# A change to a kernel

A Trainium2 kernel in raw Bass. Each change is traced through the code before it is run; then its result is given, and at the end why.

## The inputs

From the reference program:

~~~python
D_MODEL = 2048
BATCH = 1
SEQ = 256
DEPTH = 1
CHUNK = 64
H_A = 8
DK_A = 128
DV_A = 128
D_A = H_A * DK_A
H_B = 8
DH_B = 128
D_B = H_B * DH_B
N_PAST_CHUNKS = 8
BAND = N_PAST_CHUNKS + 1
REL_FUTURE = CHUNK - 1
REL_PAST = 2 * CHUNK - 1
N_REL = REL_FUTURE + REL_PAST + 1
D_FF = -(-8 * D_MODEL // (3 * 256)) * 256
N_IN = 4 * D_A + 3 * D_B + 2 * D_MODEL
EPS = 1e-6
HEAD_DIM = 128
MIX_WIDTH = D_MODEL
NSA_HEADS = MIX_WIDTH // 2 // HEAD_DIM
NSA_KV_GROUPS = 2
NSA_HPG = NSA_HEADS // NSA_KV_GROUPS
MOBA_HEADS = MIX_WIDTH // 2 // HEAD_DIM
CMP_LEN = 32
CMP_STRIDE = 16
CMP_HIDDEN = HEAD_DIM
SEL_LEN = 64
SEL_TOPK = 16
WINDOW = 512
MOBA_BLOCK = 256
MOBA_TOPK = 3
D_FF_2 = 4 * D_MODEL
ROPE_THETA = 10000.0
NSA_Q_CHUNK = 64
MOBA_Q_CHUNK = 16
NSA_Q_W = NSA_HEADS * HEAD_DIM
NSA_KV_W = NSA_KV_GROUPS * HEAD_DIM
NSA_GATE_W = 3 * NSA_HEADS
MOBA_W = MOBA_HEADS * HEAD_DIM
IN_WIDTHS = (NSA_Q_W,) + (NSA_KV_W,) * 6 + (NSA_GATE_W, MOBA_W, MOBA_W, MOBA_W)
def setup_inputs(seed=0):
    out = dict(first_inputs(seed))
    for name, value in second_inputs(seed + 1).items():
        if name != "x":
            out[name + "_2"] = value
    return out
def setup_inputs(seed=0):
    import zlib
    import numpy as np
    out = dict(_drawn_inputs(seed))
    spreads = {}
    factors = {'b_gate': 8.0,
     'norm_mix': 5.456,
     'norm_ffn': 15.317,
     'hgrn_lb_logits': 2.867,
     'hgrn_out_gain': 7.875,
     'q_gain': 8.0,
     'k_gain': 8.0,
     'rel_bias': 22.733,
     'b_ada_2': 12.529,
     'pre_norm_mix_2': 47.143,
     'post_norm_mix_2': 200.0,
     'cmp_k_pos_2': 64.0,
     'cmp_v_pos_2': 165.602,
     'pre_norm_ffn_2': 200.0,
     'post_norm_ffn_2': 200.0,
     'cmp_k_w1_2': 4.017,
     'cmp_k_w2_2': 4.114,
     'cmp_v_w1_2': 3.511,
     'cmp_v_w2_2': 2.873}
    for name, (base, spread) in spreads.items():
        noise = np.random.default_rng([zlib.crc32(name.encode()), seed]).standard_normal(out[name].shape)
        drawn = base * np.exp(spread * noise) if base else spread * noise
        out[name] = __import__('jax').numpy.asarray(drawn.astype(out[name].dtype))
    for name, factor in factors.items():
        out[name] = (out[name] * factor).astype(out[name].dtype)
    return out
~~~

## The kernel

This version passes the check below. Parts that the changes do not touch are left out, as marked.

~~~python
from contextlib import ExitStack
import numpy as np
import concourse.bass as bass
from concourse import mybir
F32 = mybir.dt.float32
F32R = mybir.dt.float32r
U8 = mybir.dt.uint8
ACT = mybir.ActivationFunctionType
ALU = mybir.AluOpType
AX = mybir.AxisListType
ds = bass.ds
P = 128
T = 256
TT = T // P
D = 2048
KT = D // P
H = 8
# ... lines 18 to 31 left out
KU = 2
GCOL = 512
UW = KU * GCOL
NRAW = 4
NSPLIT = 4
GT = GCOL // P
# ... lines 38 to 46 left out
CONST = {}
# ... lines 48 to 54 left out
N_PAIRED = 7
EXT = 384
# ... lines 57 to 82 left out
PHASES = {}
def plan():
    v = g = 0
    for name, groups, units in (
            ("f", 2, 8), ("q", 2, 8), ("i", 2, 8), ("g", 2, 8), ("qb", 2, 8), ("kb", 2, 8), ("vb", 2, 8),
            ("gate_a", 4, 8), ("proj_a", 4, 4), ("gate_b", 4, 8), ("proj_b", 4, 4), ("out", 4, 8), ("ffn1", 66, 4),
            ("cmp_kv", 1, 8), ("qn", 2, 8), ("selwin", 2, 8), ("moba", 6, 8), ("wo", 8, 4), ("ffn2", 48, 4)):
        PHASES[name] = (v, g)
# ... lines 91 to 102 left out
class Place:
    def __init__(self):
        self.u = self.v = self.g = self.a = self.j = 0
        self.ou = self.ov = self.og = self.oa = 0
        self.at, self.ada, self.looping = 0, (), False
    def phase(self, name):
        self.at, self.ada = 0, ADA[name]
    def follows(self):
        self.at += 1
        return self.at - 1 in self.ada
    def past(self):
        self.u += 1
        self.j = (self.j + 1) % 8
        self.a += self.j == 0
        return self.j == 0
    def enter(self, i, u, v, g, a=0):
        self.ou, self.ov, self.og, self.oa, self.looping = i * u, i * v, i * g, i * a, True
    def leave(self, n, u, v, g, a=0):
        self.ou = self.ov = self.og = self.oa = 0
# ... lines 122 to 126 left out
def build(nc, A, out, scratch):
    with ExitStack() as ctx:
        def sb(name, shape, dt=F32):
            return ctx.enter_context(nc.sbuf_tensor(name, shape, dt))
        sems = {}
        def S(name):
            if name not in sems:
                sems[name] = ctx.enter_context(nc.semaphore(name))
            return sems[name]
# ... lines 136 to 138 left out
        whi = sb("whi", [P, NSPLIT, UW], F32R)
        wlo = sb("wlo", [P, NSPLIT, UW], F32R)
        hHL = sb("hHL", [P, 2, KT, T], F32R)
        hH, hL = hHL[:, 0], hHL[:, 1]
        yH = sb("yH", [P, H, T], F32R)
        yL = sb("yL", [P, H, T], F32R)
# ... lines 145 to 161 left out
        acc = ctx.enter_context(nc.psum_tensor("acc", [P, 2, 2 * GCOL], F32))
        W = ctx.enter_context(nc.psum_tensor("W", [P, 4, 512], F32))
        Wf = W[:].rearrange("p a b -> p (a b)")
        def blk(i, n=1):
            return arena[:, i * BLK:int((i + n) * BLK)]
        def tiles(ap, t=T):
            return ap.rearrange("p (k t) -> p k t", t=t)
# ... lines 169 to 194 left out
        TH = H * P
# ... lines 196 to 208 left out
        def odd(ap, t):
            at = TH + P - 1 if t else 1
# ... lines 211 to 213 left out
        def tokens(ap):
            return ap.rearrange("p (t n) -> p t n", t=TT)
        def cols(ap, c):
            return ap[:, :, c * GCOL:(c + 1) * GCOL]
        X = tokens(blk(2, 2))
        gtmp = blk(4, 0.5)
        gt2 = tokens(gtmp)
        act32 = blk(5)
        junk = blk(6).rearrange("p (c t n) -> p c t n", c=2, t=TT)
        O = tokens(blk(0, 2))
        OB = tokens(blk(8, 2))
# ... lines 225 to 236 stand in the diff
        vwin = arena[:, 2560:3072].rearrange("p (t n) -> p t n", t=TT)
        cx = blk(9)
        cxp = [y[:].rearrange("p a b -> p (a b)")[:, 0:60 * CMP_LEN].rearrange("p (l e c) -> p l e c", e=2, c=30)
               for y in (yH, yL)]
        hidP = W[0:60, 3, 0:256].rearrange("p (k n) -> p k n", k=2)
        hidS = W[:, 3, 256:316].rearrange("p (k c) -> p k c", k=2)
# ... lines 243 to 296 left out
        def mask_of(kind, t, head):
# ... lines 298 to 301 left out
            at = CONST["causal"]
# ... lines 303 to 305 left out
        def _(sp):
            pl = Place()
            def load(src, shape=None, split=True):
# ... lines 309 to 311 left out
                dst = raw[:, s].rearrange("p (k n) -> p k n", k=shape or KU)
# ... lines 313 to 320 left out
            def group(w, c0, units, k0=0):
                for u in range(units):
                    load(wv[w][:, k0 + u * KU:k0 + (u + 1) * KU, c0:c0 + GCOL])
# ... lines 324 to 330 left out
            for u in range(8):
                src = A["xT"].rearrange("(k p) t -> p k t", p=P)[:, KU * u:KU * (u + 1)]
# ... lines 333 to 373 left out
            def ffn1(i, down):
                pl.phase("ffn1" if down else "ffn1_first")
                for half in range(2):
                    for u in range(8):
                        load(wv["w_ffn_in"][:, u * KU:(u + 1) * KU, ds(i * GCOL + half * D_FF1, GCOL)])
                if down:
                    for g in range(4):
                        for u in range(2):
                            load(wv["w_ffn_out"][:, ds(i * GT + (u * KU - GT), KU), g * GCOL:(g + 1) * GCOL])
# ... lines 383 to 417 left out
            def down(i):
# ... lines 419 to 440 left out
        def _(pool):
            def gate_bias(n):
                src = bass.AP(A["b_gate"].tensor, n * GCOL, [[0, P], [1, GCOL]])
# ... lines 444 to 459 left out
            src = bass.AP(scratch.tensor, 0, [[1, P], [EXT, H], [1, T]])
# ... lines 461 to 490 left out
        def _(act):
            pl = Place()
            def hi():
                s, v = pl.u % NRAW, pl.v % NSPLIT
                act.wait_ge(landed[s], 16 * (pl.u // NRAW + 1) + pl.ou * (16 // NRAW))
                if pl.v >= NSPLIT:
                    act.wait_ge(S("w_used"), pl.v + pl.ov - NSPLIT + 1)
                act.activation(whi[:, v], raw[:, s], ACT.Copy).then_inc(S("w_hi"), 1)
                pl.u += 1
                pl.v += 1
                if pl.follows():
                    pl.past()
            def group(units=8, hooks={}, begin=0):
                for u in range(begin, units):
                    hi()
                    if u in hooks:
                        hooks[u]()
                pl.g += 1
# ... lines 509 to 513 left out
            SQUARED = {1: 0, 2: 4, 3: 8, 5: 11}
            def token_square(k, c, src, tiles=TT):
                at = SQUARED[k] + c
# ... lines 517 to 575 left out
            def q_copy(i):
                def run():
                    act.wait_ge(S("fq_turn"), 2 + i + 1)
                    src = acc[:, i].rearrange("p (h t s) -> p t h s", h=GT, t=TT)
# ... lines 580 to 587 left out
            def level_exp(l):
                def run():
                    act.wait_ge(S("c_diff"), l)
                    k, q = dec[:, 0:TH], dec[:, TH:2 * TH]
                    src = q if l < N_PAIRED else Cb[:, TH:2 * TH]
# ... lines 593 to 639 left out
            def head_square(k):
                def run():
                    src = (ob, qb, kb)[k]
# ... lines 643 to 681 left out
            def att(n, n0, n1):
                if n0 <= n - 3 < n1 and jobs[n - 3][7]:
                    kind, q, k, vs, y, head, fst, lst, gt = jobs[n - 3]
                    act.wait_ge(S("att_pv"), n - 3 + 1)
                    src = W[:, 3, (head % 2) * T:(head % 2 + 1) * T].rearrange("p (j t) -> p j t", t=P)
# ... lines 687 to 762 left out
            def hi_x1(c):
                def run():
                    act.wait_ge(S("w_used"), PHASES["out"][0] + 24 + 2 * c + 2)
# ... lines 766 to 782 left out
            G1 = PHASES["ffn1"][1]
            def ffn_sig(g, vpos):
                act.wait_ge(S("w_used"), vpos)
                a = tokens(acc[:, g % 2])
                for t in range(TT):
                    ins = act.activation(gt2[:, t], a[:, t], ACT.Sigmoid, scale=rs[:, 1, t:t + 1])
                ins.then_inc(S("ff_sig"), 1)
# ... lines 790 to 805 stand in the diff
                for _ in range(4):
                    hi()
                if down:
                    for _ in range(8):
                        hi()
                pl.g += 6 if down else 2
            ffn1(4, False, 0)
            with act.Fori(0, 10) as i:
                pl.enter(i, 32, 24, 6, 1)
# ... lines 815 to 821 stand in the diff
            root_table()
            for c, ahead in enumerate((0, 2, 1, 1)):
                for _ in range(ahead):
                    hi()
                act.wait_ge(S("ff_sum"), 40 + c + 1)
                token_square(2, c, X, TT if c < 3 else 1)
# ... lines 828 to 830 left out
            act.activation(wgh, wg, ACT.Copy).then_inc(S("wg_hi"), 1)
            def values(g, v, dst):
                def run():
                    act.wait_ge(S("w_used"), v)
                    act.activation(dst, tokens(acc[:, g % 2])[:, :, T:], ACT.Copy).then_inc(S("kv_in"), 1)
                return run
            def headed(e, g, dst, width=1024):
                def run():
                    act.wait_ge(S("rope_turn"), e + 1)
                    act.activation(dst, acc[:, g % 2, 0:width], ACT.Copy).then_inc(S("headed"), 1)
# ... lines 841 to 844 left out
            def row_copy(n):
                def run():
                    act.wait_ge(S("row_mm"), n + 1)
                    act.activation(rowT, W[0:KT, 2, 0:P], ACT.Copy).then_inc(S("row_sb"), 1)
                return run
            group(hooks={3: values(gg, v2 + 8, roped[0][:, :, T:]), 6: headed(0, gg, blk(0, 0.5)), 7: row_copy(0)})
            def x_hi(kind):
                def run():
                    act.wait_ge(S("cx"), kind + 1)
                    src = cx[:, kind * 1024:kind * 1024 + 960].rearrange("p (l c) -> p l c", c=30)
                    act.activation(cxp[kind][:, :, 0], src, ACT.Copy).then_inc(S("cx_hi"), 1)
# ... lines 856 to 862 left out
            def gates_rows():
                act.wait_ge(S("gates_mm"), 1)
                act.activation(gateT, W[0:2 * N_GATE, 2, 0:T], ACT.Copy).then_inc(S("gates_rows"), 1)
# ... lines 866 to 961 left out
            half_square(1)
            half_root(4, 0, 2)
            half_root(3, 1, 3)
            hi()
            mixed_squares(1)
            half_root(4, 1, 4)
# ... lines 968 to 994 stand in the diff
                    act.wait_ge(S("f2_act"), 2 * n)
                first_part(n, 0)
                for _ in range(4):
                    hi()
                pl.g += 2
            def second(n, downs, last=False):
                if not downs:
                    pl.phase("ffn2")
                for _ in range(4):
                    hi()
                act.wait_ge(S("w_used"), pl.v + pl.ov - 4)
                act.wait_ge(S("f2_act"), 2 * n + 1)
# ... lines 1007 to 1034 left out
            for c, ahead in enumerate((4, 2, 0)):
                for _ in range(ahead):
                    hi()
                act.wait_ge(S("f2_sum"), 28 + c + 1)
# ... lines 1039 to 1048 left out
        def _(pe):
            pl = Place()
            def mm(o, l, r, start, stop):
                return pe.matmul(o, l, r, start=start, stop=stop, skip_group_check=True)
            def group(units, xh, xl, free, k0=0, ready=None, mid=None, hooks={}, a=None):
                for name, value in free:
                    pe.wait_ge(S(name), value)
                a = acc[:, pl.g % 2] if a is None else a
                for u in range(units):
                    if ready:
                        ready(u)
                    v = pl.v % NSPLIT
                    def products(x, w, start, stop):
                        for k in range(KU):
                            kt = k0 + u * KU + k
                            first = start and u == 0 and k == 0
                            last = stop and u == units - 1 and k == KU - 1
                            wt = w[:, v, k * GCOL:(k + 1) * GCOL]
                            for t in range(TT):
                                ins = mm(a[:, t * GCOL:(t + 1) * GCOL], x[:, kt, t * P:(t + 1) * P], wt, first, last)
                        return ins
                    pe.wait_ge(S("w_hi"), pl.v + pl.ov + 1)
                    products(xh, whi, True, False)
                    if mid:
                        mid(u)
                    products(xl, whi, False, False)
                    pe.wait_ge(S("unit_done"), pl.u + pl.ou + 1)
                    products(xh, wlo, False, True).then_inc(S("w_used"), 1)
                    pl.u += 1
                    pl.v += 1
                    if pl.follows():
                        pl.past()
# ... lines 1081 to 1110 stand in the diff
                a = acc[:, pl.g % 2] if a is None else a
                for t in range(TT):
                    for u in range(units):
                        v = (pl.v + u) % NSPLIT
                        def products(x, w, start, stop):
                            for k in range(KU):
                                kt = u * KU + k
                                first = start and u == 0 and k == 0
                                last = stop and u == units - 1 and k == KU - 1
                                ins = mm(a[:, t * GCOL:(t + 1) * GCOL], x[:, kt, t * P:(t + 1) * P],
                                         w[:, v, k * GCOL:(k + 1) * GCOL], first, last)
                            return ins
                        if t == 0:
                            if ready:
                                ready(u)
                            pe.wait_ge(S("w_hi"), pl.v + u + 1)
                        products(xh, whi, True, False)
                        products(xl, whi, False, False)
                        if t == 0:
                            pe.wait_ge(S("unit_done"), pl.u + u + 1)
                        products(xh, wlo, False, True).then_inc(S("w_used") if t else S("first_half"), 1)
# ... lines 1132 to 1139 left out
            def turn(src, ps, sem):
                for m in range(GT):
                    for t in range(TT):
                        ins = pe.transpose(ps[:, m * T + t * P:m * T + (t + 1) * P], src[:, t, m * P:(m + 1) * P], ident)
                ins.then_inc(S(sem), 1)
            def row_turn(n, a):
                def run():
                    pe.wait_ge(S("row_cols"), n + 1)
                    pe.transpose(W[0:KT, 2, 0:P], modA[:, a], ident).then_inc(S("row_mm"), 1)
# ... lines 1149 to 1175 left out
            def level(l):
                def run():
                    if l == 0:
                        pe.wait_ge(S("first_level"), 4)
                        pe.wait_ge(S("q_in"), 2)
                        for t in range(TT):
                            for h in range(H):
                                at = (t * H + h) * P
# ... lines 1184 to 1313 left out
            def pair_ready(first):
                def run(u):
                    pe.wait_ge(S("pair_lo"), first + u + 1)
# ... lines 1317 to 1337 left out
            def turn_x1(c):
                pe.wait_ge(S("x1"), c + 1)
                if c == 0:
                    pe.wait_ge(S("m_lo"), 4)
                if c:
                    pe.wait_ge(S("h_ready"), c)
                turn(cols(X, c), turned, "h_turn")
            pl.phase("out")
# ... lines 1346 to 1354 stand in the diff
                      mid=None if down else h_ready(1, "h_lo"), hooks=hooks)
                group(8, hH, hL, free[1:2])
                if down:
                    down1(n, (("ff_g", n + 1), ("ff_act", n + 1)))
# ... lines 1359 to 1370 stand in the diff
            pl.leave(9, 32, 24, 6, 1)
            down1(11, (("ff_sum", 39), ("ff_sum", 40)), last=True)
            later = modulated(2, 2, 2, acc[:, (PHASES["cmp_kv"][1] + 1) % 2], ("ff_sum", (41, 44, 44, 44)), (0, 2, 8))
            def rope_turn(e, g, heads=GT):
                def run():
                    pe.wait_ge(S("roped"), e + 1)
                    for m in range(heads):
                        for t in range(TT):
                            ins = pe.transpose(acc[:, g % 2, m * T + t * P:m * T + (t + 1) * P],
# ... lines 1380 to 1387 left out
            def cmp_unit(kind, u):
                def run():
                    if u == 0:
                        pe.wait_ge(S("cx_lo"), kind + 1)
                    pe.wait_ge(S("unit_done"), pl.u + 1)
# ... lines 1393 to 1398 left out
                    ins.then_inc(S("w_used"), 1)
# ... lines 1400 to 1455 left out
            for i, at in enumerate(((2, 3), (0, 2, 3), (0, 2, 3), (0, 2, 3))):
                hooks = {}
                for u in at:
                    hooks[u] = slot(n, N_N, N_M)
                    n += 1
                group(4, yH, yL, frees[i:i + 1], ready=pair_ready(4), hooks=hooks)
            assert n == N_M + 3
            frees = (("wo_in", 3), ("wo_in", 4), ("o_sum", 1), ("o_sum", 2))
            pl.phase("wo")
            for i in range(3):
# ... lines 1466 to 1474 stand in the diff
                    group(4, hH if last else yH, hL if last else yL, free[g], hooks=hooks.get(g, {}), a=DOWN[g])
                if last:
# ... lines 1477 to 1491 stand in the diff
            for n in range(1, 8):
                ffn2(n)
            down2(8, ((("f2_sum", 25),), (("f2_sum", 26), ("row_sb", 2)), (("f2_sum", 27),), (("f2_sum", 28),)),
                  {0: {0: row_turn(1, 3)}}, last=True)
        @block.vector
        def _(dve):
# ... lines 1498 to 1503 left out
            def lo(n=1):
                for _ in range(n):
                    s, v = pl.u % NRAW, pl.v % NSPLIT
                    dve.wait_ge(S("w_hi"), pl.v + pl.ov + 1)
                    dve.tensor_tensor(wlo[:, v], raw[:, s], whi[:, v].bitcast(F32), ALU.subtract)\
                       .then_inc(S("unit_done"), 1)
                    pl.u += 1
                    pl.v += 1
                    if pl.follows():
                        ada_unit()
            def ada_unit():
                s = pl.u % NRAW
                dve.wait_ge(landed[s], 16 * (pl.u // NRAW + 1) + pl.ou * (16 // NRAW))
                n = pl.a * 8 + pl.j
                o = stage[:, pl.j:pl.j + 1] if pl.looping else part[:, n:n + 1]
                dve.tensor_tensor_reduce(raw[:, s], raw[:, s], crow[:, pl.j % 2 * UW:(pl.j % 2 + 1) * UW], 1.0, 0.0,
                                         ALU.mult, ALU.add, o).then_inc(S("unit_done"), 1)
                if pl.looping and pl.j == 7:
                    dve.wait_ge(S("unit_done"), pl.u + pl.ou + 1)
                    dve.tensor_copy(part[:, ds((pl.a + pl.oa) * 8, 8)], stage[:]).then_inc(S("staged"), 1)
                pl.past()
            def modulation(n, c0, c1, staged):
                dve.wait_ge(S("unit_done"), pl.u)
# ... lines 1527 to 1534 left out
            def group(units=8, hooks={}, begin=0):
                for u in range(begin, units):
                    lo()
                    if u in hooks:
                        hooks[u]()
                pl.g += 1
            def token_total(k):
                dve.wait_ge(S("nm_sq"), 4 * k)
                dve.tensor_reduce(tot, ssq[:].rearrange("p c t -> p t c"), AX.X, ALU.add).then_inc(S("nm_tot"), 1)
# ... lines 1544 to 1547 left out
            def h_low(index, h32, c):
                dve.wait_ge(S("h_hi"), 4 * (index - 1) + c + 1)
                q = slice(4 * c, 4 * c + 4)
                dve.tensor_tensor(hL[:, q], h32[:, q], hH[:, q].bitcast(F32), ALU.subtract).then_inc(S("h_lo"), 1)
# ... lines 1552 to 1681 left out
            def take(l):
# ... lines 1683 to 1686 left out
                for t in range(TT):
                    if l:
                        dims = [[P, H], [2 * b, P // (2 * b)], [1, b]]
                        at = t * b
                        dst = strided(ST, TH + P - 1, [[P, H], [-2 * b, P // (2 * b)], [-1, b]]) if t else strided(ST, b, dims)
                        mask = strided(lmask[:, (l + 1) * P:(l + 2) * P], at, [[0, H]] + dims[1:])
                    else:
                        dims = [[P, H], [1, P]]
                        at = t * TH
                        dst = by_tile(ST, t)
# ... lines 1697 to 1833 left out
            def by_gate_b(i):
                def run():
                    g, m = cols(sgb, i), cols(M, i)
                    dve.wait_ge(S("gate_in"), i + 5)
                    dve.wait_ge(S("w_used"), PHASES["proj_b"][0] + 4 * (i + 1))
                    dve.tensor_tensor(g, g, tokens(acc[:, (PHASES["proj_b"][1] + i) % 2]), ALU.mult).then_inc(S("pb_in"), 1)
                    dve.wait_ge(S("pb_in"), i + 1)
                    dve.wait_ge(S("pa_in"), i + 1)
                    dve.tensor_tensor(m, m, g, ALU.add).then_inc(S("merged"), 1)
# ... lines 1843 to 1851 left out
            def merged_low(c):
                q = slice(4 * c, 4 * c + 4)
                dve.wait_ge(S("m_hi"), c + 1)
                dve.tensor_tensor(hL[:, q], tiles(turned), hH[:, q].bitcast(F32), ALU.subtract).then_inc(S("m_lo"), 1)
# ... lines 1856 to 1859 left out
            def add_x(i):
                def run():
                    if i == 0:
                        dve.wait_ge(S("x_again"), 16)
                    dve.wait_ge(S("w_used"), PHASES["out"][0] + 8 * (i + 1))
                    x = cols(X, i)
                    dve.tensor_tensor(x, x, tokens(acc[:, (PHASES["out"][1] + i) % 2]), ALU.add).then_inc(S("x1"), 1)
# ... lines 1867 to 1886 left out
            lo()
            add_x(3)()
            lo()
            h_low(1, mT, 3)
            token_total(1)
            lo(2)
# ... lines 1893 to 1899 stand in the diff
                x = cols(X, g)
                dve.tensor_tensor(x, x, tokens(acc[:, (PHASES["ffn1"][1] + g) % 2]), ALU.add).then_inc(S("ff_sum"), 1)
            def ffn1(n, begin, before, down):
                here = lambda: pl.v + pl.ov
# ... lines 1904 to 1928 stand in the diff
                if not down:
                    pl.phase("ffn1")
# ... lines 1931 to 1943 stand in the diff
            with dve.Fori(0, 9) as i:
# ... lines 1945 to 1952 stand in the diff
            lo(2)
            add_down(0, 11, pl.v - 4)
            lo(2)
            add_down(1, 11, pl.v - 4)
            modulation(15, 0, 60, 9)
            scaled(0, "pre_mix", 16, 1.0)
# ... lines 1959 to 1965 left out
            last = cols(X, 3)[:, 1]
# ... lines 1967 to 1970 left out
            dve.tensor_tensor(wgl, wg, wgh.bitcast(F32), ALU.subtract).then_inc(S("wg_lo"), 1)
            def rotated(e, g, v, heads=GT):
                def run():
                    dve.wait_ge(S("w_used"), v)
# ... lines 1975 to 1987 left out
                    dve.tensor_tensor(r, r, w, ALU.add).then_inc(S("roped"), 1)
                return run
            def blocks(kind):
                def run():
                    dve.wait_ge(S("headed"), 1)
                    base = arena[:, 0:1]
                    src = bass.AP(base.tensor, base.offset + kind * 2 * T,
# ... lines 1995 to 1998 left out
                    dve.tensor_tensor(o, src, pos, ALU.add).then_inc(S("cx"), 1)
                return run
            def blocks_low(kind):
                def run():
                    src = cx[:, kind * 1024:kind * 1024 + 960].rearrange("p (l c) -> p l c", c=30)
# ... lines 2004 to 2007 left out
            def hidden_rows():
                dve.wait_ge(S("w_used"), PHASES["selwin"][0] + 16)
# ... lines 2010 to 2058 left out
            def wo_add(i):
                def run():
                    dve.wait_ge(S("wo_in"), i + 1)
                    dve.wait_ge(S("w_used"), PHASES["wo"][0] + 16 + 4 * (i + 1))
                    o = cols(O, i)
                    dve.tensor_tensor(o, o, tokens(acc[:, (PHASES["wo"][1] + i) % 2]), ALU.add).then_inc(S("o_sum"), 1)
                return run
            def by_row(c, summed, rows):
                def run():
# ... lines 2068 to 2070 left out
                    dve.tensor_tensor(cols(OB, c), cols(O, c), r, ALU.mult).then_inc(S("by_row"), 1)
# ... lines 2072 to 2081 left out
            def half_sum(t):
                dve.wait_ge(S("w_used") if t else S("first_half"), used if t else 4)
                o = cols(O, 3)[:, t]
                dve.tensor_tensor(o, o, tokens(acc[:, (PHASES["wo"][1] + 3) % 2])[:, t], ALU.add).then_inc(S("o_half"), 1)
                dve.wait_ge(S("o_half"), t + 1)
                dve.tensor_tensor(cols(OB, 3)[:, t], o, rowB[:, 3 * GCOL:4 * GCOL], ALU.mult).then_inc(S("by_row"), 1)
            def half_total(t):
                dve.tensor_reduce(tot[:, t:t + 1], ssq[:, :, t], AX.X, ALU.add).then_inc(S("half_tot"), 1)
            def half_rstd(k, t, n, sem="half_rs"):
                dve.wait_ge(S("half_root"), n)
                return dve.reciprocal(rs[:, k, t:t + 1], rs[:, k, t:t + 1]).then_inc(S(sem), 1)
            def mix(t):
                dve.wait_ge(S("by_row"), 3 + t + 1)
                for c in range(4):
                    x = cols(X, c)[:, t]
                    dve.scalar_tensor_tensor(out=x, in0=cols(OB, c)[:, t], scalar=rs[:, 3, t:t + 1], in1=x,
                                             op0=ALU.mult, op1=ALU.add).then_inc(S("x_mix"), 1)
# ... lines 2099 to 2113 left out
            mix(1)
            dve.wait_ge(S("mix_sq"), 8)
            half_total(1)
            half_rstd(4, 1, 4, "rs_in")
            lo(1)
# ... lines 2119 to 2138 stand in the diff
                    dve.wait_ge(S("f2_sum"), (n - 1) * 4 + g)
                else:
                    dve.wait_ge(S("zeroed"), 3)
                o = cols(O, g)
                dve.tensor_tensor(o, o, tokens(DOWN[g]), ALU.add).then_inc(S("f2_sum"), 1)
            def ffn2(n, begin, before, down, last=False):
# ... lines 2145 to 2168 stand in the diff
            ffn2(0, 5, False, False)
            ffn2(1, 4, False, True)
            with dve.Fori(0, 2) as i:
                pl.enter(i, 72, 64, 12, 1)
                for r in (2, 3):
                    ffn2(i * 2 + r, 0, True, True)
            pl.leave(2, 72, 64, 12, 1)
            ffn2(6, 0, True, True)
            ffn2(7, 0, True, True, last=True)
# ... lines 2178 to 2190 left out
            dve.wait_ge(S("f2_sum"), 31)
            last_acc = tokens(DOWN[3])
            last_row = rowB[:, 3 * GCOL:4 * GCOL]
            for t in range(TT):
                dve.wait_ge(S("w_used") if t else S("first_half"), pl.v if t else 8)
                o, by = cols(O, 3)[:, t], cols(OB, 3)[:, t]
                dve.tensor_tensor(o, o, last_acc[:, t], ALU.add).then_inc(S("o_half"), 1)
                dve.wait_ge(S("o_half"), 2 + t + 1)
                dve.tensor_tensor(by, o, last_row, ALU.mult).then_inc(S("by_row"), 1)
                dve.wait_ge(S("nm_sq"), 14)
                dve.wait_ge(S("half_sq"), 2 + t + 1)
                dve.tensor_reduce(tot[:, t:t + 1], ssq[:, :, t], AX.X, ALU.add).then_inc(S("half_tot"), 1)
# ... lines 2203 to 2206 left out
                for c in range(4):
                    x = cols(X, c)[:, t]
                    dve.scalar_tensor_tensor(out=x, in0=cols(OB, c)[:, t], scalar=rs[:, 5, t:t + 1], in1=x,
                                             op0=ALU.mult, op1=ALU.add).then_inc(S("x_done"), 1)
_RAW = ["w_in", "w_proj_a", "w_proj_b", "w_out", "w_ffn_in", "w_ffn_out", "w_in_2", "cmp_k_w1_2",
        "cmp_k_w2_2", "cmp_v_w1_2", "cmp_v_w2_2", "w_o_2", "w_up_2", "w_down_2"]
def kernel(**inputs):
# ... lines 2214 to 2232 left out
    A = {n: nc.dram_tensor(f"in_{n}", a.shape, mybir.dt.from_np(a.dtype), kind="ExternalInput").ap()
         for n, a in arrays.items()}
    out = nc.dram_tensor("out", (T, D), F32, kind="ExternalOutput").ap()
    scratch = nc.dram_tensor("bias_ext", (H, EXT), F32, kind="Internal").ap()
# ... lines 2237 to 2239 left out
~~~

## The check

Each version is built for the chip and then run in the instruction-level simulator with its race detector on. The run must end, and the outputs must be finite and agree with the reference within bounds. A version can fail by a data race, a semaphore race, a deadlock, NaN or inf, wrong values, a read of memory that it has not written, or a refusal by the build. The simulator fills memory that was never written with NaN and refuses most reads of bytes that still belong to an earlier tile.

## Change 1, to the kernel above

~~~diff
--- before.py
+++ after.py
@@ -225,12 +225,10 @@
         rowB = blk(7)
         h32 = tiles(blk(4, 2))
         turned = Wf[:, 0:2 * GCOL]
-        UP = [W[:], acc[:].rearrange("p a (b n) -> p (a b) n", n=GCOL)]
-        DOWN = [Wf[:, 0:2 * GCOL], Wf[:, 2 * GCOL:], acc[:, 0], acc[:, 1]]
-        def act_turned(n, h):
-            if isinstance(n, int) and n == 1:
-                return tiles(acc[:, (PHASES["ffn2"][1] + h) % 2])
-            return tiles(act32[:, h * 1024:(h + 1) * 1024])
+        UP = [acc[:, (PHASES["ffn2"][1] + h) % 2] for h in range(2)]
+        DOWN = [Wf[:, 0:2 * GCOL], Wf[:, 2 * GCOL:], UP[0], UP[1]]
+        gated_turned = act32[:, 1024:2048]
+        act_turned = [blk(10)[:, h * 1024:(h + 1) * 1024] for h in range(2)]
         kvc = tiles(blk(0, 0.5))
         ksel, kwin = tiles(arena[:, 1024:1536]), tiles(arena[:, 1536:2048])
         vsel = arena[:, 2048:2560].rearrange("p (t n) -> p t n", t=TT)
@@ -790,16 +788,16 @@
             def ffn1(begin, down, n):
                 if down:
                     pl.phase("ffn1")
-                    hi(); hi(); hi(); hi()
+                    for _ in range(9):
+                        hi()
                     act.wait_ge(S("ff_turn"), n)
-                    act.wait_ge(S("w_used"), pl.v + pl.ov - 4)
-                    act.activation(yH[:, 0:GT], tiles(turned), ACT.Copy).then_inc(S("ff_hi"), 1)
-                    hi(); hi(); hi(); hi()
+                    act.wait_ge(S("w_used"), pl.v + pl.ov - 9)
+                    act.activation(yH[:, 0:GT], tiles(gated_turned), ACT.Copy).then_inc(S("ff_hi"), 1)
+                    for _ in range(3):
+                        hi()
                 else:
-                    for _ in range(begin, 8):
+                    for _ in range(begin, 12):
                         hi()
-                for _ in range(4):
-                    hi()
                 if not down:
                     act.wait_ge(S("rs_in"), 1)
                 ffn_sig(pl.g, pl.v + pl.ov - 4)
@@ -815,7 +813,7 @@
                 ffn1(0, True, i + 1)
             pl.leave(10, 32, 24, 6, 1)
             act.wait_ge(S("ff_turn"), 11)
-            act.activation(yH[:, GT:], tiles(turned), ACT.Copy).then_inc(S("ff_hi"), 1)
+            act.activation(yH[:, GT:], tiles(gated_turned), ACT.Copy).then_inc(S("ff_hi"), 1)
             for _ in range(8):
                 hi()
             pl.g += 4
@@ -968,27 +966,24 @@
             hi()
             modulated(3, 48)
             def turned_hi(n, h, dst):
-                if isinstance(n, int) and n == 1:
-                    act.wait_ge(S("f2_turn"), h + 1)
-                else:
-                    act.wait_ge(S("f2_act"), 2 * n - 1 + h)
-                act.activation(dst[:, 4 * h:4 * h + 4], act_turned(n, h), ACT.Copy).then_inc(S("f2_hi"), 1)
+                act.wait_ge(S("f2_turn"), 2 * n - 1 + h)
+                act.activation(dst[:, 4 * h:4 * h + 4], tiles(act_turned[h]), ACT.Copy).then_inc(S("f2_hi"), 1)
             def first_part(n, h):
-                if isinstance(n, int) and n == 0:
-                    act.activation(gtmp, acc[:, (pl.g + h) % 2], ACT.Relu).then_inc(S("f2_relu"), 1)
-                else:
-                    act.activation(tiles(gtmp), UP[h][:, :, T:], ACT.Copy).then_inc(S("f2_relu"), 1)
+                act.activation(gtmp, UP[h], ACT.Relu).then_inc(S("f2_relu"), 1)
             def up(begin, n, prev):
                 for u in range(begin, 4):
                     hi()
                 if prev:
                     act.wait_ge(S("w_used"), pl.v + pl.ov - 4)
                     turned_hi(n, 0, yH)
-                for _ in range(3 - max(0, begin - 4)):
+                behind = 3 if prev and not begin else 8 - max(4, begin)
+                if prev and begin:
+                    behind = 7
+                for _ in range(behind):
                     hi()
                 if prev:
                     turned_hi(n, 1, yH)
-                for _ in range(5):
+                for _ in range(12 - max(4, begin) - behind):
                     hi()
                 act.wait_ge(S("w_used"), pl.v + pl.ov - 4)
                 if prev:
@@ -1081,30 +1076,6 @@
                     if u in hooks:
                         hooks[u]()
                 pl.g += 1
-            def turned_group(units, o, free, hooks={}):
-                for name, value in free:
-                    pe.wait_ge(S(name), value)
-                for u in range(units):
-                    v = pl.v % NSPLIT
-                    pe.wait_ge(S("w_hi"), pl.v + pl.ov + 1)
-                    for k in range(KU):
-                        for c in range(GT):
-                            mm(o[:, c].rearrange("p (e t) -> p e t", e=2),
-                               whi[:, v, k * GCOL + c * P:k * GCOL + (c + 1) * P], hHL[:, :, u * KU + k],
-                               u == 0 and k == 0, False)
-                    pe.wait_ge(S("unit_done"), pl.u + pl.ou + 1)
-                    for k in range(KU):
-                        for c in range(GT):
-                            ins = mm(o[:, c, 0:T], wlo[:, v, k * GCOL + c * P:k * GCOL + (c + 1) * P], hH[:, u * KU + k],
-                                     False, u == units - 1 and k == KU - 1)
-                    ins.then_inc(S("w_used"), 1)
-                    pl.u += 1
-                    pl.v += 1
-                    if pl.follows():
-                        pl.past()
-                    if u in hooks:
-                        hooks[u]()
-                pl.g += 1
             def halved_group(units, xh, xl, free, ready=None, a=None):
                 for name, value in free:
                     pe.wait_ge(S(name), value)
@@ -1346,9 +1317,6 @@
             for i in range(4):
                 hooks = {3: lambda: turn_x1(i - 1)} if i else {1: turn_merged(3)}
                 group(8, hH, hL, (("pb_in", 3 + i) if i < 2 else ("x1", i - 1),), ready=merged_ready, hooks=hooks)
-            def turn_act(n):
-                pe.wait_ge(S("ff_act"), n)
-                turn(tokens(act32[:, 0:1024]), turned, "ff_turn")
             def ffn1(n, free, down, hooks={}):
                 pl.phase("ffn1" if down else "ffn1_first")
                 group(8, hH, hL, free[0:1], ready=None if down else h_ready(1, "h_hi"),
@@ -1359,12 +1327,10 @@
             def down1(n, free, last=False):
                 pe.wait_ge(S("ff_lo"), n)
                 for g in range(4):
-                    if g == 2 and not last:
-                        turn_act(n + 1)
                     group(2, yH, yL, free[g:g + 1] if g < 2 else (("ff_sum", (n - 1) * 4 + g - 1),),
                           k0=GT if last else 0)
             ffn1(0, (("x1", 3), ("x1", 4)), False, hooks={1: lambda: turn_x1(3)})
-            ffn1(1, (("ff_g", 1), ("ff_act", 1)), True, hooks={1: lambda: turn_act(1)})
+            ffn1(1, (("ff_g", 1), ("ff_act", 1)), True)
             with pe.Fori(0, 9) as i:
                 pl.enter(i, 32, 24, 6, 1)
                 ffn1(i + 2, (("ff_sum", i * 4 + 3), ("ff_sum", i * 4 + 4)), True)
@@ -1466,9 +1432,6 @@
                 group(4, hH, hL, frees[i:i + 1], ready=pair_ready(8))
             halved_group(4, hH, hL, frees[3:4], ready=pair_ready(8))
             later3 = modulated(3, 4, 3, acc[:, (PHASES["ffn2"][1] + 1) % 2], ("x_mix", (5, 6, 7, 8)), (14, 8, 8))
-            def turn_first(h):
-                pe.wait_ge(S("f2_act"), 1 + h)
-                turn(tokens(act32[:, h * 1024:(h + 1) * 1024]), acc[:, (PHASES["ffn2"][1] + h) % 2], "f2_turn")
             def down2(n, free, hooks={}, last=False):
                 pe.wait_ge(S("f2_lo"), 2 * n)
                 for g in range(3 if last else 4):
@@ -1477,15 +1440,11 @@
                     halved_group(4, hH, hL, free[3], a=DOWN[3])
             def ffn2(n):
                 pl.phase("ffn2")
-                if n > 1:
-                    first, second = (("f2_sum", 4 * n - 6),), (("f2_sum", 4 * n - 4),)
-                else:
-                    first, second = (), (("f2_act", 2), ("f2_lo", 2))
-                hooks = {1: lambda: turn_first(0), 4: lambda: turn_first(1)} if n == 1 else {}
-                turned_group(8, UP[0], first, hooks=hooks)
-                turned_group(8, UP[1], second)
-                w_free, acc_free = (("f2_act", 2 * n + 1),), (("f2_act", 2 * n + 2),)
-                down2(n, (w_free, w_free, acc_free, acc_free))
+                first, second = ("f2_sum", 4 * n - 5) if n > 1 else ("f2_relu", 1), ("f2_sum", 4 * n - 4) if n > 1 else ("f2_relu", 2)
+                group(8, hH, hL, (first,), a=UP[0])
+                group(8, hH, hL, (second,), a=UP[1])
+                down2(n, ((("f2_sum", 4 * n - 7),) if n > 1 else (), (("f2_sum", 4 * n - 6),) if n > 1 else (),
+                          (("f2_relu", 2 * n + 1),), (("f2_relu", 2 * n + 2),)))
             pl.phase("ffn2_first")
             group(8, hH, hL, (("o_sum", 3),), ready=mod_ready(3, "h_mod_hi"), mid=mod_ready(3, "h_mod_lo"), hooks=later3)
             group(8, hH, hL, (("o_half", 2),))
@@ -1893,7 +1852,20 @@
             token_rstd(1)
             def product_low(n, q=slice(0, GT)):
                 dve.wait_ge(S("ff_hi"), n)
-                dve.tensor_tensor(yL[:, q], tiles(turned), yH[:, q].bitcast(F32), ALU.subtract).then_inc(S("ff_lo"), 1)
+                dve.tensor_tensor(yL[:, q], tiles(gated_turned), yH[:, q].bitcast(F32), ALU.subtract).then_inc(S("ff_lo"), 1)
+            def block_turns(src, dst, at, n, sem):
+                for i in range(at, at + n):
+                    a, j = i // 4, i % 4
+                    tok, feat = slice(32 * a, 32 * a + 32), slice(32 * j, 32 * j + 32)
+                    x = tokens(src)[tok].rearrange("p t (m f) -> p t m f", f=P)[:, :, :, feat]
+                    o = tiles(dst)[feat].rearrange("p m (t c) -> p t m c", c=P)[:, :, :, tok]
+                    ins = dve.transpose(o, x)
+                if at + n == 16:
+                    ins.then_inc(S(sem), 1)
+            def gated_turns(at, units, each):
+                for u in range(units):
+                    lo()
+                    block_turns(act32[:, 0:1024], gated_turned, at + each * u, each, "ff_turn")
             def add_down(g, n, v):
                 dve.wait_ge(S("w_used"), v)
                 dve.wait_ge(S("ff_sum"), (n - 1) * 4 + g) if not isinstance(n, int) or (n - 1) * 4 + g > 0 else None
@@ -1904,25 +1876,26 @@
                 if down and not begin:
                     pl.phase("ffn1")
                 if before:
-                    lo(2)
+                    gated_turns(8, 2, 1)
                     add_down(2, n - 1, here() - 4)
-                    lo(2)
+                    gated_turns(10, 2, 1)
                     add_down(3, n - 1, here() - 4)
+                    gated_turns(12, 4, 1)
+                    lo()
                     product_low(n)
-                    lo(4)
+                    lo(3)
+                elif down:
+                    gated_turns(0, 4, 4)
+                    lo()
+                    product_low(n)
+                    lo(3)
                 else:
-                    if down:
-                        lo(4 - begin)
-                        product_low(n)
-                        lo(4)
-                    else:
-                        lo(8 - begin)
+                    lo(12 - begin)
                 def gated(dst, a, sem):
                     for t in range(TT):
                         ins = dve.scalar_tensor_tensor(out=dst[:, t], in0=tokens(a)[:, t], scalar=rs[:, 1, t:t + 1],
                                                        in1=gt2[:, t], op0=ALU.mult, op1=ALU.mult)
                     ins.then_inc(S(sem), 1)
-                lo(4)
                 dve.wait_ge(S("ff_sig"), n + 1)
                 gated(gt2, acc[:, PHASES["ffn1"][1] % 2], "ff_g")
                 lo(4)
@@ -1931,13 +1904,12 @@
                 lo(4)
                 dve.wait_ge(S("w_used"), here() - 4)
                 dve.wait_ge(S("ff_g"), n + 1)
+                gated(tokens(act32[:, 0:1024]), acc[:, (PHASES["ffn1"][1] + 1) % 2], "ff_act")
+                dve.wait_ge(S("ff_act"), n + 1)
                 if down:
-                    dve.wait_ge(S("ff_turn"), n)
-                gated(tokens(act32[:, 0:1024]), acc[:, (PHASES["ffn1"][1] + 1) % 2], "ff_act")
-                if down:
-                    lo(2)
+                    gated_turns(0, 2, 2)
                     add_down(0, n, here() - 4)
-                    lo(2)
+                    gated_turns(4, 2, 2)
                     add_down(1, n, here() - 4)
             ffn1(0, 6, False, False)
             ffn1(1, 4, False, True)
@@ -1945,8 +1917,10 @@
                 pl.enter(i, 32, 24, 6, 1)
                 ffn1(i + 2, 0, True, True)
             pl.leave(9, 32, 24, 6, 1)
+            block_turns(act32[:, 0:1024], gated_turned, 8, 8, "ff_turn")
+            lo()
             product_low(11, slice(GT, 2 * GT))
-            lo(2)
+            lo()
             add_down(2, 10, pl.v - 4)
             lo(2)
             add_down(3, 10, pl.v - 4)
@@ -2119,20 +2093,18 @@
             dve.wait_ge(S("rs_in"), 3)
             dve.wait_ge(S("x_mix"), 8)
             modulated(4, 3, 2, 48, acc[:, (PHASES["ffn2"][1] + 1) % 2])
-            def square(i, n, turned):
+            def square(i, n):
                 dve.wait_ge(S("f2_relu"), 2 * n + i + 1)
-                o = act32[:, i * 1024:(i + 1) * 1024]
-                if turned:
-                    dve.tensor_tensor(tiles(o), UP[i][:, :, 0:T], tiles(gtmp), ALU.add).then_inc(S("f2_lin"), 1)
-                    dve.wait_ge(S("f2_lin"), 2 * n + i - 1)
-                    dve.scalar_tensor_tensor(out=o, in0=o, scalar=0.0, in1=o, op0=ALU.max, op1=ALU.mult)\
-                       .then_inc(S("f2_act"), 1)
-                else:
-                    dve.tensor_tensor(o, gtmp, gtmp, ALU.mult).then_inc(S("f2_act"), 1)
+                dve.tensor_tensor(act32[:, i * 1024:(i + 1) * 1024], gtmp, gtmp, ALU.mult).then_inc(S("f2_act"), 1)
+                dve.wait_ge(S("f2_act"), 2 * n + i + 1)
+            def square_turns(h, at, units, each):
+                for u in range(units):
+                    lo()
+                    block_turns(act32[:, h * 1024:(h + 1) * 1024], act_turned[h], at + each * u, each, "f2_turn")
             def square_low(n, h, lo=yL, hi=yH):
                 q = slice(4 * h, 4 * h + 4)
                 dve.wait_ge(S("f2_hi"), 2 * n - 1 + h)
-                dve.tensor_tensor(lo[:, q], act_turned(n, h), hi[:, q].bitcast(F32), ALU.subtract).then_inc(S("f2_lo"), 1)
+                dve.tensor_tensor(lo[:, q], tiles(act_turned[h]), hi[:, q].bitcast(F32), ALU.subtract).then_inc(S("f2_lo"), 1)
             def add_down2(g, n, v):
                 dve.wait_ge(S("w_used"), v)
                 if not isinstance(n, int) or (n - 1) * 4 + g > 0:
@@ -2145,24 +2117,34 @@
                 here = lambda: pl.v + pl.ov
                 if down and not begin:
                     pl.phase("ffn2")
-                lo(max(0, 4 - begin))
                 if before:
+                    square_turns(1, 12, 4, 1)
                     add_down2(3, n - 1, here() - 4)
-                if down:
                     square_low(n, 0)
-                lo(3 - max(0, begin - 4))
-                if down:
+                    lo(3)
                     square_low(n, 1)
-                lo(5)
-                square(0, n, down)
-                lo(4)
+                    lo(5)
+                elif down:
+                    square_low(n, 0)
+                    square_turns(1, 0, 4, 2)
+                    square_turns(1, 8, 2, 4)
+                    lo()
+                    square_low(n, 1)
+                    lo()
+                else:
+                    lo(12 - begin)
+                square(0, n)
+                square_turns(0, 0, 4, 2)
                 if not down:
                     pl.phase("ffn2")
-                lo(4)
-                square(1, n, down)
+                square_turns(0, 8, 4, 2)
+                square(1, n)
                 if down:
                     for g in range(3):
-                        lo(4)
+                        if last:
+                            square_turns(1, 8 * g, 4, 2) if g < 2 else lo(4)
+                        else:
+                            square_turns(1, 4 * g, 4, 1)
                         add_down2(g, n, here() - 4)
                         if last and g < 2:
                             square_low(n + 1, g, hL, hH)
~~~

### Trace

1. Hunks in order.
- UP becomes the two acc halves (banks 0-1 and 2-3 of acc). DOWN[2:] becomes UP. gated_turned is act32[:, 1024:2048]. act_turned is the two halves of blk(10).
- ACT ffn1: nine hi, ff_turn, the yH copy, three hi. The tail reads gated_turned.
- ACT ffn2: turned_hi waits f2_turn; first_part is always Relu into gtmp; counts in up change.
- PE: turned_group, turn_act and turn_first go. ffn2 uses group, and the free lists change.
- DVE ffn1: block_turns spread between lo; ff_turn now comes from DVE; ff_act is waited on.
- DVE tail: block_turns 8..15.
- DVE ffn2: square, square_turns, and f2_turn from DVE.

2. Is block_turns the right permutation? For i=6: a=1, j=2. The input is partitions 32..63, [t=2][m=4][32 features at m*128+64]. The output is partitions 64..95, [t][m][32 tokens at t*128+32], with m stepping 256. Each 32x32 block goes to out[feature, m, t*128+token]. Sixteen values of i cover the 4x4 grid. The Trainium skill gives the Vector transpose as independent 32x32 blocks into SBUF, which is this use. Both operands start on quadrants, each has one input, and each later dim stays within its partition's row. Layout correct.

3. ffn1 chunks. Step n writes act32[0:1024] with ff_act, then `dve.wait_ge(S("ff_act"), n + 1)` before any turn reads it. gated_turns(0,2,2) gives 0..3 and (4,2,2) gives 4..7. The next step gives 8,9; 10,11; 12..15, and only 15+1==16 increments. For n=1, (0,4,4) gives all 16. The tail `block_turns(..., 8, 8, ...)` completes n=11 after turns 0..7 of step 10. ff_turn therefore reaches 1..11, as ACT waits. Vector's queue is strict FIFO, so the last increment covers the earlier turns.

4. Can ffn1 deadlock? Step start V. ACT does hi V..V+8, then waits ff_turn n. DVE needs lo V..V+7 for turn 15, then lo V+8, then waits ff_hi. Nine hi feed nine lo. hi V+8 needs w_used V+5; PE's up units need only hH, so they advance. In the tail ACT waits ff_turn 11 before any hi, and DVE turns before its first lo. Counts: n=0 has 12-6=6 against 2+4; n=1 has 4+1+3=8 against 0+4+4; a loop step has 2+2+4+1+3=12. The add_down thresholds are still V-2 and V. No cycle.

5. Were orderings lost with the removed PE turn? gt2: ffn_sig of step n overwrites what gated of n-1 read; ACT waits ff_turn n, which follows ff_act n on DVE. yH: `act.wait_ge(S("w_used"), pl.v + pl.ov - 9)` equals V, so the previous down1 has ended. yL is written after ff_hi, hence after that too. gated_turned is rewritten by step n's turns after product_low(n), which waited for ACT's read. The removed ff_turn wait guarded a PE read of act32; the reader is now DVE itself, and product_low(n) waits ff_hi n, which ACT raises after ff_turn n, before gated writes act32. All covered.

6. ffn2 turn counts. n=0: square(0) sets f2_act 1 and waits for it; h0 turns 0..7 then 8..15 give f2_turn 1. n=1: h1 turns 0..7 over units 4..7 and 8..15 over units 8,9 give 2; lo unit 10; square_low(1,1). ACT with begin=4: turned_hi(1,0) waits 1, seven hi are units 4..10, turned_hi(1,1) waits 2, and one hi is unit 11. They match. Middle n=2: the previous downs gave h1 turns 0..3, 4..7, 8..11; now 12..15 give 4. h0 of n=1 gave 3. ACT waits 3 after four hi, then 4 after three more; DVE has lo 4, low, lo 3, low. Match. In step 7, h0 gives 15 and h1 over eight down units gives 16.

7. Could the last step stall? ACT's turned_hi(8, h, hH) calls are among lines left out. f2_turn 16 needs lo of eight down units, where f2_act 16 needed none. If ACT called turned_hi(8,1) before eight hi, it would stall. DVE's printed square_low sits after four and eight units, a pairing ACT mirrors elsewhere; the deciding line is left out, so nothing printed shows a failure.

8. Buffer reuse in ffn2. act_turned[0] is rewritten after square(0,n), behind square_low(n,0), which waited f2_hi. act_turned[1] is rewritten behind square_low(n,1). act32 h1 is overwritten by square(1,n) behind square_low(n,1), which waited f2_hi 2n, raised by ACT after f2_turn 2n. gtmp: ACT waits f2_act 2n and 2n+1. The extent of arena and other uses of blk(10) are in omitted lines; OB occupies 8 and 9, so no printed name overlaps.

9. PSUM. UP[0] is acc of parity PHASES["ffn2"][1]; first_part(0) used pl.g parity. The modulation hook writes the (…+1)%2 half during the first group, which fits the same parity. n=1 first waits f2_relu 1 and second f2_relu 2: the ACT reads. n=2 waits f2_sum 3 and 4, the adds from DOWN[2] and DOWN[3] of step 1. Its W halves wait f2_sum 1 and 2. The acc downs wait f2_relu 5 and 6, step 2's reads. n=1's empty frees for W: down2 already waited f2_lo 2, behind all earlier ACT and DVE use of W. The Trainium skill makes a collision a matter of bank and quadrant; the halves lie in different banks. The conditional tuple parses as two pairs, and free[g] is a tuple of pairs.

10. Values. group yields token-major products, Relu then square is max(x,0)x, and the turned layout is what down2 contracts. hH and hL are stored as before, and the three split products remain.

11. Weighing. No printed place fails. The riskiest new access is the split transpose of act32 into gated_turned across a loop edge, closed by the ff_act wait and the single ff_turn increment at turn 15. The remaining doubt is blk(10) and the unseen ACT tail. The forecast is a pass.

Verdict before the run: it passes the check (chance of passing: 77 in 100).

### Result

The version passed the check. It also gave the right result on a Trainium2 chip.

## Why change 1 passed

A near version deadlocked:

~~~text
DeadlockException: Deadlock detected!
simulate(): machine quiescent with 53 timeline(s) still parked — deadlock:
  core 0 I-17778: parked on SemWait { wait: SyncWait { sync_type: semaphore, id: 147, ant_name: Some("w_hi"), wait_mode: sem_ge_imm, wait_value: Some(266), wait_reg: None }, receive_overhead_ns: 7 }
  core 0 I-20261: parked on SemWait { wait: SyncWait { sync_type: semaphore, id: 110, ant_name: Some("unit_done"), wait_mode: sem_ge_reg, wait_value: None, wait_reg: Some("SP_tmp_1203") }, receive_overhead_ns: 0 }
[cut]
~~~

From that version to this one:

~~~diff
--- before.py
+++ after.py
@@ -1877,16 +1877,17 @@
                     pl.phase("ffn1")
                 if before:
-                    gated_turns(4, 2, 1)
+                    gated_turns(8, 2, 1)
                     add_down(2, n - 1, here() - 4)
-                    gated_turns(6, 2, 1)
+                    gated_turns(10, 2, 1)
                     add_down(3, n - 1, here() - 4)
-                    gated_turns(8, 4, 2)
+                    gated_turns(12, 4, 1)
                     lo()
                     product_low(n)
                     lo(3)
                 elif down:
-                    gated_turns(0, 4, 2)
-                    gated_turns(8, 4, 2)
+                    gated_turns(0, 4, 4)
+                    lo()
                     product_low(n)
+                    lo(3)
                 else:
                     lo(12 - begin)
@@ -1907,7 +1908,7 @@
                 dve.wait_ge(S("ff_act"), n + 1)
                 if down:
-                    gated_turns(0, 2, 1)
+                    gated_turns(0, 2, 2)
                     add_down(0, n, here() - 4)
-                    gated_turns(2, 2, 1)
+                    gated_turns(4, 2, 2)
                     add_down(1, n, here() - 4)
             ffn1(0, 6, False, False)
@@ -1917,5 +1918,5 @@
                 ffn1(i + 2, 0, True, True)
             pl.leave(9, 32, 24, 6, 1)
-            block_turns(act32[:, 0:1024], gated_turned, 4, 12, "ff_turn")
+            block_turns(act32[:, 0:1024], gated_turned, 8, 8, "ff_turn")
             lo()
             product_low(11, slice(GT, 2 * GT))
~~~

The deciding place is the handshake in `ffn1` for n=1. ACT issues nine `hi()`, then blocks on `act.wait_ge(S("ff_turn"), n)`. DVE has to finish the sixteenth block turn with only those nine units converted.

DVE's n=0 call already did units 0..3 of step 1 in its trailing `lo(4)`, so n=1 starts at unit 4. `gated_turns(0, 4, 4)` spends units 4..7 on turns 0..15 and increments `ff_turn`. The following `lo()` is unit 8, the ninth and last that ACT has prepared, and `product_low(n)` then meets `ff_hi`.

In the near version, `gated_turns(0, 4, 2)` and `gated_turns(8, 4, 2)` spread the turns over units 4..11. Units 9 to 11 are needed before turn 15, while ACT holds the tenth `hi()` behind `ff_turn`.

By the printed phase sizes, `ffn1` starts at unit 240 and n=1 at 256. Nine `hi()` bring `w_hi` to 265, and unit 265 waits for 266: the message's parked value. The waiter is likely DVE's `lo`; PE's `group` can park on the same value. SP's `unit_done` wait follows from that.

Loop steps, not run apart from this, have turn 15 by unit 7 in both versions. The rule comes from the code's own waits.

The trace in hindsight. The forecast was right. Step 4 decided it: it set nine `hi` against turn 15 at unit V+7 and one more `lo` at V+8, exactly the margin that the near version exceeded for n=1. It did not say that DVE's n=1 begins at V+4, though its count 4+1+3=8 fits that. One clause of step 4 is too strong: PE's up groups do not need only `hH`; they also wait their frees, `ff_sum` in loop steps, which DVE's `add_down` raises after units V+1 and V+3, so the conclusion stands. Step 6 took ACT's begin of 4 for n=1 from a call not printed. Step 7 rested on the left-out ACT calls for n=8, and step 8 on the left-out arena extent and other uses of `blk(10)`. The simulator pass and the correct chip result close those doubts for this version.

To carry over. When work that ends in a semaphore increment is spread over a producer-paced loop, count how many units the producer issues before it waits on that increment, separately for the first step, whose units may have been started early by the step before.
